# A change to a kernel

A Trainium2 kernel in raw Bass. Each change is traced through the code before it is run; then its result is given, and at the end why.

## The inputs

From the reference program:

~~~python
D_MODEL = 1024
BATCH = 1
SEQ = 1024
DEPTH = 1
N_META = 16
GRID_W = 64
HEAD_DIM = 64
N_Q_HEADS = 8
N_KV_HEADS = 2
GQA_GROUP = N_Q_HEADS // N_KV_HEADS
ATTN_WIDTH = N_Q_HEADS * HEAD_DIM
KV_WIDTH = N_KV_HEADS * HEAD_DIM
FOURIER_GROUPS = 8
FOURIER_GROUP_DIM = 64
FOURIER_WIDTH = FOURIER_GROUPS * FOURIER_GROUP_DIM
MIX_WIDTH = FOURIER_WIDTH + ATTN_WIDTH
IN_WIDTH = 2 * FOURIER_WIDTH + ATTN_WIDTH + 2 * KV_WIDTH + ATTN_WIDTH
SPLIT_POINTS = (FOURIER_WIDTH, 2 * FOURIER_WIDTH, 2 * FOURIER_WIDTH + ATTN_WIDTH,
                2 * FOURIER_WIDTH + ATTN_WIDTH + KV_WIDTH,
                2 * FOURIER_WIDTH + ATTN_WIDTH + 2 * KV_WIDTH)
Q_BLOCK = 128
ROPE_THETA = 10000.0
AXIS_ROT_DIM = HEAD_DIM // 2
AXIS_N_FREQ = AXIS_ROT_DIM // 2
EPS = 1e-6
PLE_DIM = 256
D_MIX = D_MODEL
RET_HEADS = 4
RET_HEAD_DIM = 128
RET_WIDTH = RET_HEADS * RET_HEAD_DIM
RET_CHUNK = 128
MLA_HEADS = 8
MLA_NOPE_DIM = 64
MLA_ROPE_DIM = 32
MLA_V_DIM = 64
MLA_Q_LORA = 384
def setup_inputs(seed=0):
    out = dict(first_inputs(seed))
    for name, value in second_inputs(seed + 1).items():
        if name != "x":
            out[name + "_2"] = value
    return out
def setup_inputs(seed=0):
    import zlib
    import numpy as np
    out = dict(_drawn_inputs(seed))
    spreads = {}
    factors = {'b_fmix': 3.725,
     'q_norm_g': 8.0,
     'k_norm_g': 8.0,
     'mla_q_norm_2': 7.703,
     'mla_kv_norm_2': 5.123,
     'ple_norm_2': 3.581,
     'b_ple_gate_2': 8.0,
     'ret_gn_w_2': 8.0}
    for name, (base, spread) in spreads.items():
        noise = np.random.default_rng([zlib.crc32(name.encode()), seed]).standard_normal(out[name].shape)
        drawn = base * np.exp(spread * noise) if base else spread * noise
        out[name] = __import__('jax').numpy.asarray(drawn.astype(out[name].dtype))
    for name, factor in factors.items():
        out[name] = (out[name] * factor).astype(out[name].dtype)
    return out
~~~

## The kernel

This version passes the check below. Parts that the changes do not touch are left out, as marked.

~~~python
from contextlib import ExitStack
import numpy as np
import concourse.bass as bass
from concourse import mybir
F32 = mybir.dt.float32
F32R = mybir.dt.float32r
BF16 = mybir.dt.bfloat16
I32 = mybir.dt.int32
ALU = mybir.AluOpType
ACT = mybir.ActivationFunctionType
AX = mybir.AxisListType
P = 128
T = 1024
# ... lines 14 to 56 left out
class Signal:
    def __init__(self, sem, step):
        self.sem, self.step, self.value, self.at, self.counted = sem, step, 0, {}, False
    def up(self, *names):
        self.value += self.step
        for n in names:
            assert not self.counted or self.at[n] == self.value, n
            self.at[n] = self.value
        return self.sem, self.step
    def on(self, name):
        return self.sem, self.at[name] if self.counted else self.at.get(name, self.step)
    def now(self):
        return self.sem, self.value
class Counting:
    def then_inc(self, sem, by):
        return self
    def wait_ge(self, sem, value):
        return self
# ... lines 75 to 78 left out
def two_block_kernel(nc, xT, pT, pos, slabs, cols, squares, rope1, dft, wf, cd, outT):
    with ExitStack() as ctx:
# ... lines 81 to 97 left out
        ONE = at("one", [P, 1], F32, 26.75)
# ... lines 99 to 107 left out
        Q1 = at("q1", [P, 4, T], F32, 121.25)
# ... lines 109 to 135 left out
        QST = [at(f"qst{j}", [P, T], F32R, (199, 101.25)[j]) for j in range(2)]
# ... lines 137 to 205 left out
        MUL, ADD, SUB, MAX = ALU.mult, ALU.add, ALU.subtract, ALU.max
        psum = signal("psum_written")
        acted = signal("act_written")
        vec = signal("dve_written")
        pooled = signal("pool_written")
# ... lines 211 to 235 left out
        def split_done(s):
            return (vec if on_vector(s) else pooled).on(("split", s))
# ... lines 238 to 256 left out
        def split(e, s):
# ... lines 258 to 261 left out
            e.tensor_tensor(WH[j][:, :], RAW[:, j, :], ONE[:, 0:1].to_broadcast([P, 1024]), MUL
                            ).then_inc(*pooled.up(("high", s)))
            e.wait_ge(*pooled.on(("high", s)))
            e.tensor_tensor(WL[j][:, :], RAW[:, j, :], WH[j][:, :], SUB).then_inc(*pooled.up(("split", s)))
# ... lines 266 to 270 left out
        def dve_split(e, s):
            j = s % 2
            e.wait_ge(*acted.on(("high", s)))
            e.tensor_tensor(WL[j][:, :], RAW[:, j, :], WH[j][:, :], SUB).then_inc(*vec.up(("split", s)))
# ... lines 275 to 281 left out
        def token_root(e, pair, n, w, name, meta=False, off=0):
            o = 18 * off
            t = e.activation(TOK[:, o:o + 8 * w], PS[pair][:, 0, 0:8 * w], ACT.Sqrt, scale=1.0 / n, bias=col("eps"))
            if meta:
                m = slice(o + 8 * w, o + 9 * w)
# ... lines 287 to 289 left out
        def token_reciprocal(e, w, name, meta=False, off=0):
            o = 18 * off
            t = e.reciprocal(TOK[:, o:o + 8 * w], TOK[:, o:o + 8 * w])
            if meta:
                m = slice(o + 8 * w, o + 9 * w)
                t = e.reciprocal(TOK[0:META, m], TOK[0:META, m])
            t.then_inc(*vec.up(name))
        def repeat(e, src, w, rb, name, meta=False):
            t = e.activation(rb.rearrange("p (c n) -> p c n", n=P // w),
                             src[:, 0:8 * w].unsqueeze(2).to_broadcast([P, 8 * w, P // w]), ACT.Copy)
            if meta:
                t = e.activation(RBM[0:META, :].rearrange("p (c n) -> p c n", n=P // w),
                                 src[0:META, 8 * w:9 * w].unsqueeze(2).to_broadcast([META, w, P // w]), ACT.Copy)
# ... lines 303 to 309 left out
        def place_all(e, pair, src, name, meta=None):
            for c in range(8):
                t = e.transpose(PS[pair][:, c // 4, (c % 4) * P:(c % 4) * P + P], src[:, c:c + 1].to_broadcast([P, P]),
                                SQC[:, 0, :])
            if meta is not None:
                t = e.transpose(PS[meta][:, 0, 0:META], src[0:META, 8:9].to_broadcast([META, P]),
# ... lines 316 to 331 left out
        def half_spread(e, pair, src, h, name):
            for c in range(4):
                t = e.transpose(PS[pair][:, h, c * P:c * P + P], src[:, 4 * h + c:4 * h + c + 1].to_broadcast([P, P]),
# ... lines 335 to 344 left out
        def x_low(kt):
            return (pooled if low_on_pool(kt) else vec).on(("x low", kt))
# ... lines 347 to 371 left out
        def dve_norm1(e):
# ... lines 373 to 383 left out
            for m in range(KT + 1):
# ... lines 385 to 390 left out
                if m >= 1 and not low_on_pool(m - 1):
                    e.wait_ge(*acted.on(("x high", m - 1)))
                    e.tensor_tensor(XL[:, m - 1, :], TMP[2 + (m - 1) % 2][:, :], XH[:, m - 1, :], SUB
                                    ).then_inc(*vec.up(("x low", m - 1)))
        def pool_norm1(e):
            e.memset(ONE[:, :], 1.0).then_inc(*pooled.up("one"))
            e.wait_ge(*pooled.on("one"))
            split(e, 0)
            split(e, 1)
            for m in range(KT):
                if low_on_pool(m):
                    e.wait_ge(*acted.on(("x high", m)))
                    e.tensor_tensor(XL[:, m, :], TMP[2 + m % 2][:, :], XH[:, m, :], SUB
                                    ).then_inc(*pooled.up(("x low", m)))
# ... lines 405 to 478 left out
        def dve_head_norm(e, j):
            pair, out = norm_pair[j], K1 if j == 0 else Q1[:, j - 1, :]
# ... lines 481 to 559 left out
        def dve_fold(e):
            e.wait_ge(*vec.on(("heads", 4)))
            e.tensor_tensor(FE[:, :, 0:NM], FT[:, :, 0:NM], FT[:, :, L:L - NM:-1], ADD)
            e.tensor_tensor(FO[:, :, 0:NM], FT[:, :, 0:NM], FT[:, :, L:L - NM:-1], SUB).then_inc(*vec.up("ft folded"))
# ... lines 564 to 567 left out
            for a in range(2):
                for h in range(2):
                    rows = slice(64 * h, 64 * h + 64)
# ... lines 571 to 583 left out
        def pe_fourier(e):
# ... lines 585 to 594 left out
            e.wait_ge(*landed["ct"].on("all"))
            e.wait_ge(*landed["st"].on("all"))
            for n in range(8):
                dt, h = divmod(n, 2)
                p = four_pair(MT5 + n)
                fourier_free(e, MT5 + n)
                c0, cn = h * (NL // 2), NL // 2
                for a, (G_, TB) in enumerate(((GA, CT), (GB, ST))):
                    for mt in range(MT5):
                        w = min(P, NM - mt * P)
                        t = e.matmul(PS[p][:, a, 0:cn], lhsT=G_[0:w, mt, dt * P:dt * P + P],
                                     rhs=TB[0:w, mt, c0:c0 + cn], start=mt == 0, stop=mt == MT5 - 1,
                                     skip_group_check=True)
                t.then_inc(*psum.up(("four", n)))
        def act_fourier(e):
            e.wait_ge(*vec.on(("gate", 7)))
            for mt in range(MT5):
                w = min(P, NM - mt * P)
                e.wait_ge(*psum.on(("mixed", mt)))
                e.activation(GA[0:w, mt, :], PS[four_pair(mt)][0:w, 0, :], ACT.Copy)
                e.activation(GB[0:w, mt, :], PS[four_pair(mt)][0:w, 1, :], ACT.Copy).then_inc(*acted.up(("mixed", mt)))
            for kv in range(2):
                mine, rest = slice(64 * kv, 64 * kv + 64), slice(64 - 64 * kv, 128 - 64 * kv)
                if kv == 0:
                    e.wait_ge(*vec.on(("heads", 0)))
                e.activation(KHH[kv][mine, :], K1[mine, :], ACT.Copy).then_inc(*acted.up(("k high", kv)))
                e.activation(KHH[kv][rest, :], K1[mine, :], ACT.Copy).then_inc(*acted.up(("k both", kv)))
            for n in range(8):
                cn = NL // 2
                e.wait_ge(*psum.on(("four", n)))
                if n >= 1:
                    e.wait_ge(*vec.on(("four", n - 1)))
                e.activation(QSB[:, 0:cn], PS[four_pair(MT5 + n)][:, 1, 0:cn], ACT.Copy
                             ).then_inc(*acted.up(("four", n)))
        def dve_fourier(e):
            for kv in range(2):
                mine, rest = slice(64 * kv, 64 * kv + 64), slice(64 - 64 * kv, 128 - 64 * kv)
                e.wait_ge(*acted.on(("k high", kv)))
                e.tensor_tensor(KLL[kv][mine, :], K1[mine, :], KHH[kv][mine, :], SUB)
                e.tensor_tensor(KLL[kv][rest, :], K1[mine, :], KHH[kv][mine, :], SUB).then_inc(*vec.up(("k low", kv)))
            for n in range(8):
                dt, h = divmod(n, 2)
                c0, cn = h * (NL // 2), NL // 2
                p = PS[four_pair(MT5 + n)]
                k0 = META - 1 if h == 0 else 0
                k1 = cn if h == 0 else cn - 1
                e.wait_ge(*acted.on(("four", n)))
                e.scalar_tensor_tensor(out=PSB[:, 0:cn], in0=p[:, 0, 0:cn], scalar=col("b_fmix", dt), in1=QSB[:, 0:cn],
                                       op0=ADD, op1=SUB).then_inc(*vec.up(("four minus", n)))
                r0 = c0 + 1 + k0 - META
                seg = GT[:, dt, r0:r0 + cn - k0]
                e.wait_ge(*vec.on(("four minus", n)))
                e.scalar_tensor_tensor(out=seg, in0=PSB[:, k0:cn], scalar=0.5, in1=seg, op0=MUL, op1=MUL)
                e.scalar_tensor_tensor(out=PSB[:, cn:2 * cn], in0=p[:, 0, 0:cn], scalar=col("b_fmix", dt),
                                       in1=QSB[:, 0:cn], op0=ADD, op1=ADD).then_inc(*vec.up(("four", n)))
                seg = GT[:, dt, T - (c0 + k1):T - (c0 + 1) + 1]
                e.wait_ge(*vec.on(("four", n)))
                e.scalar_tensor_tensor(out=seg, in0=PSB[:, cn + k1 - 1:cn - 1:-1], scalar=0.5, in1=seg,
                                       op0=MUL, op1=MUL).then_inc(*vec.up(("four gated", n)))
        NU, NG = 64, 16
        LAG, AHEAD = 3, 7
        MXM, NB, RSA, RSM, RI = (TINY[:, 4 * n:4 * n + 4] for n in range(1, 6))
        MXT = TINY[:, 24:32]
        scale1 = HD ** -0.5
        v_both = [PS[C][:, :, :].rearrange("p a (k c) -> p (a k) c", c=P)[:, :, 64 * kv:64 * kv + 64] for kv in range(2)]
        v_meta = [PS[Dp][0:2 * META, 0, 64 * kv:64 * kv + 64] for kv in range(2)]
        def pe_values_in(e):
            e.wait_ge(*vec.on(("four", 7)))
            for kt in range(8):
                e.transpose(PS[C][:, kt // 4, (kt % 4) * P:(kt % 4) * P + P], V1[:, kt * P:kt * P + P], SQC[:, 0, :])
            e.transpose(PS[Dp][0:2 * META, 0, 0:P], V1[:, T:L + META], SQC[:, 0, :]).then_inc(*psum.up("v turned"))
        def act_values_in(e):
            e.wait_ge(*psum.on("v turned"))
            e.wait_ge(*vec.on(("four gated", 7)))
            for kv in range(2):
                e.activation(VS1[kv][:, 0:8, 0:64], v_both[kv], ACT.Copy)
                e.activation(VS1[kv][0:2 * META, 8, 0:64], v_meta[kv], ACT.Copy).then_inc(*acted.up(("v high", kv)))
        def dve_values_in(e):
            e.wait_ge(*acted.on(("v high", 1)))
            for kv in range(2):
# ... lines 675 to 692 stand in the diff
                e.wait_ge(*acted.on(("meta s", g - 1)))
            for v in range(4):
                c0 = (4 * (g % 2) + v) * P
                o = PS[Dp][:, 0, v * META:v * META + META]
                e.matmul(o, lhsT=QST[s][:, c0:c0 + P], rhs=KHH[s][:, T:L], start=True, stop=False,
                         skip_group_check=True)
                t = e.matmul(o, lhsT=QST[s][:, c0:c0 + P], rhs=KLL[s][:, T:L], start=False, stop=True,
                             skip_group_check=True)
            t.then_inc(*psum.up(("meta s", g)))
        def pe_scores(e, u):
# ... lines 703 to 709 stand in the diff
                c = slice(h * HALF, h * HALF + HALF)
                e.matmul(PS[u % 2][:, h, :], lhsT=q, rhs=KHH[s][:, c], start=True, stop=False, skip_group_check=True)
                t = e.matmul(PS[u % 2][:, h, :], lhsT=q, rhs=KLL[s][:, c], start=False, stop=True,
                             skip_group_check=True)
            t.then_inc(*psum.up(("s", u)))
        def pe_turns(e, u):
            e.wait_ge(*pooled.on(("p", u)))
            for h in range(2):
                if u >= 1:
                    e.wait_ge(*vec.on(("p low", u - 1, h)))
                for kt in range(4):
                    c = (4 * h + kt) * P
                    t = e.transpose(PS[C][:, h, kt * P:kt * P + P], PB[u % 4][:, c:c + P], SQC[:, 0, :])
                t.then_inc(*psum.up(("turned", u, h)))
        def pe_meta_turn(e, g):
            e.wait_ge(*pooled.on(("meta parts", g)))
            e.wait_ge(*acted.on(("meta s", min(g + 2, NG - 1))))
            for x in range(4):
                t = e.transpose(PS[Dp][0:2 * META, 0, x * P:x * P + P], PMX[g % 2][:, x, :], SQC[:, 0, :])
            t.then_inc(*psum.up(("meta turned", g)))
        def pe_values(e, g, third):
            s = (g // 2) % 2
            for n in range(6 * third, min(6 * third + 6, 17)):
                kt, hl = divmod(n, 2)
                rows = slice(0, P) if kt < 8 else slice(0, 2 * META)
                rh = (PTH, PTL)[hl][g % 2][:, kt, :] if kt < 8 else PMT[:, :]
                if n == 0:
                    e.wait_ge(*vec.on(("p low", 4 * g + 3, 1)))
                    if g >= 1:
                        e.wait_ge(*vec.on(("out", g - 1)))
                if n == 16:
                    e.wait_ge(*acted.on(("meta turned", g)))
                t = e.matmul(PS[Dp][:, 1, :], lhsT=VS1[s][rows, kt, :], rhs=rh, start=n == 0, stop=n == 16,
                             skip_group_check=True)
            if third == 2:
                t.then_inc(*psum.up(("out", g)))
        def pe_attention(e):
            pe_values_in(e)
            e.wait_ge(*vec.on("v low"))
            e.wait_ge(*acted.on(("k both", 1)))
            pe_meta_scores(e, 0)
            pe_scores(e, 0)
            for u in range(NU + AHEAD):
                g, phase = divmod(u - AHEAD, 4)
                if g >= 0 and phase == 1:
                    pe_meta_turn(e, g)
                if 0 <= u - LAG < NU:
                    pe_turns(e, u - LAG)
                if u + 1 < NU:
                    pe_scores(e, u + 1)
                if g >= 0 and phase < 3:
                    pe_values(e, g, phase)
                if u % 4 == 1 and u < NU - 4:
                    pe_meta_scores(e, u // 4 + 1)
        def act_exps(e, u):
            v, g = u % 4, u // 4
            e.wait_ge(*vec.on(("bias", u)))
            if u >= 4:
                e.wait_ge(*psum.on(("turned", u - 4, 1)))
            e.activation(PB[v][:, :], both(u % 2), ACT.Exp, scale=scale1, bias=NB[:, v:v + 1],
                         accum_out=RSA[:, v:v + 1]).then_inc(*acted.up(("exp", u)))
            if v == 0 and g >= 2:
                e.wait_ge(*pooled.on(("meta parts", g - 2)))
            e.activation(PM[g % 2][:, v, :], SMC[:, g % 2, v * META:v * META + META], ACT.Exp, scale=scale1,
                         bias=NB[:, v:v + 1], accum_out=RSM[:, v:v + 1]).then_inc(*acted.up(("exps", u)))
        def act_parts(e, u):
            v, g = u % 4, u // 4
            for h in range(2):
                e.wait_ge(*psum.on(("turned", u, h)))
                if v == 0 and h == 0 and g >= 2:
                    e.wait_ge(*psum.on(("out", g - 2)))
                e.activation(PTH[g % 2][:, 4 * h:4 * h + 4, v * P:v * P + P],
                             PS[C][:, h, :].rearrange("p (k q) -> p k q", q=P), ACT.Copy
                             ).then_inc(*acted.up(("p high", u, h)))
        def act_meta_scores(e, g):
            e.wait_ge(*psum.on(("meta s", g)))
            if g >= 2:
                e.wait_ge(*vec.on(("meta max", g - 2)))
            e.activation(SMC[:, g % 2, :], PS[Dp][:, 0, 0:4 * META], ACT.Copy).then_inc(*acted.up(("meta s", g)))
        def act_attention(e):
            act_values_in(e)
            act_meta_scores(e, 0)
            for u in range(NU + AHEAD):
                g, phase = divmod(u - AHEAD, 4)
                if 0 <= u - LAG < NU:
                    act_parts(e, u - LAG)
                if u < NU:
                    act_exps(e, u)
                if g >= 0 and phase == 1:
                    e.wait_ge(*psum.on(("meta turned", g)))
                    if g >= 1:
                        e.wait_ge(*psum.on(("out", g - 1)))
                    e.activation(PMT[:, :], PS[Dp][0:2 * META, 0, :], ACT.Copy).then_inc(*acted.up(("meta turned", g)))
                if g >= 0 and phase == 3:
                    s = (g // 2) % 2
                    mine, rest = slice(64 * s, 64 * s + 64), slice(64 - 64 * s, 128 - 64 * s)
                    e.wait_ge(*psum.on(("out", g)))
                    if g >= 2:
                        e.wait_ge(*pooled.on(("gated", g - 2)))
                    e.activation(OT[g % 2][mine, :], PS[Dp][rest, 1, :], ACT.Copy).then_inc(*acted.up(("out low", g)))
                if u % 4 == 1 and u < NU - 4:
                    act_meta_scores(e, u // 4 + 1)
        def dve_meta_max(e, g):
            e.wait_ge(*acted.on(("meta s", g)))
            e.tensor_reduce(MXT[:, 4 * (g % 2):4 * (g % 2) + 4], SMC[:, g % 2, :].rearrange("p (a b) -> p a b", b=META),
                            AX.X, MAX).then_inc(*vec.up(("meta max", g)))
        def dve_maxima(e, u):
            v, g = u % 4, u // 4
            e.wait_ge(*psum.on(("s", u)))
            e.tensor_reduce(MXM[:, v:v + 1], both(u % 2), AX.X, MAX).then_inc(*vec.up(("max", u)))
            e.wait_ge(*vec.on(("max", u)))
            e.tensor_scalar(NB[:, v:v + 1], MXM[:, v:v + 1], MXT[:, 4 * (g % 2) + v:4 * (g % 2) + v + 1], -scale1,
                            MAX, MUL).then_inc(*vec.up(("bias", u)))
        def dve_norms(e, u):
            v = u % 4
            e.wait_ge(*acted.on(("exps", u)))
            e.tensor_scalar(RI[:, v:v + 1], RSA[:, v:v + 1], RSM[:, v:v + 1], 2.0, ADD, MUL
                            ).then_inc(*vec.up(("all sum", u)))
            e.wait_ge(*vec.on(("all sum", u)))
            e.reciprocal(RI[:, v:v + 1], RI[:, v:v + 1]).then_inc(*vec.up(("one over", u)))
        def dve_parts(e, u):
            v, g = u % 4, u // 4
            for h in range(2):
                e.wait_ge(*acted.on(("p high", u, h)))
                e.tensor_tensor(PTL[g % 2][:, 4 * h:4 * h + 4, v * P:v * P + P],
                                PS[C][:, h, :].rearrange("p (k q) -> p k q", q=P),
                                PTH[g % 2][:, 4 * h:4 * h + 4, v * P:v * P + P], SUB
                                ).then_inc(*vec.up(("p low", u, h)))
        def dve_outputs(e, g):
            s = (g // 2) % 2
            mine = slice(64 * s, 64 * s + 64)
            e.wait_ge(*acted.on(("out low", g)))
            e.tensor_tensor(OT[g % 2][mine, :], OT[g % 2][mine, :], PS[Dp][mine, 1, :], ADD
# ... lines 843 to 866 stand in the diff
                v, g = u % 4, u // 4
                if u < NU:
                    e.wait_ge(*vec.on(("one over", u)))
                    e.tensor_tensor(PB[v][:, :], PB[v][:, :], RI[:, v:v + 1].to_broadcast([P, T]), MUL)
                    e.tensor_tensor(PM[g % 2][:, v, :], PM[g % 2][:, v, :], RI[:, v:v + 1].to_broadcast([P, META]), MUL
# ... lines 872 to 877 stand in the diff
            if g >= 2:
                e.wait_ge(*psum.on(("meta turned", g - 2)))
            e.wait_ge(*pooled.on(("p", 4 * g + 3)))
            hi = PMS[g % 2][:, :, 0:META]
            e.tensor_tensor(hi, PM[g % 2][:, :, :], ONE[:, 0:1].unsqueeze(2).to_broadcast([P, 4, META]), MUL
                            ).then_inc(*pooled.up(("meta high", g)))
            e.wait_ge(*pooled.on(("meta high", g)))
            e.tensor_tensor(PMS[g % 2][:, :, META:2 * META], PM[g % 2][:, :, :], hi, SUB
                            ).then_inc(*pooled.up(("meta parts", g)))
        def pool_gate(e, g):
            tile, s, c0 = g // 4, (g // 2) % 2, (g % 2) * HALF
            mine = slice(64 * s, 64 * s + 64)
            seg = GT[mine, tile + 4, c0:c0 + HALF]
            e.wait_ge(*vec.on(("out", g)))
            e.wait_ge(*pooled.now())
            e.tensor_tensor(seg, OT[g % 2][mine, :], seg, MUL).then_inc(*pooled.up(("gated", g)))
            e.wait_ge(*pooled.now())
        def mh(kt, c, n):
            return MH[:, kt, c:c + n]
        def ml(kt, c, n):
            return ML[:, kt, c:c + n]
        def act_split_half(e, src, h, name):
            for m in range(KT):
                e.activation(half(MH[:, m, :], h), half(src[:, m, :], h), ACT.Copy).then_inc(*acted.up((name, "high", m, h)))
        def dve_split_half(e, src, h, name):
            for m in range(KT):
                e.wait_ge(*acted.on((name, "high", m, h)))
                e.tensor_tensor(half(ML[:, m, :], h), half(src[:, m, :], h), half(MH[:, m, :], h), SUB
                                ).then_inc(*vec.up((name, "low", m, h)))
        TWO_PI = 2 * np.pi
        C1 = 6.28125
        C2 = float(np.round((TWO_PI - C1) * 2 ** 21) / 2 ** 21)
        C3 = float(np.float32(TWO_PI - C1 - C2))
        MAGIC = float(3 << 22)
        PI_LO = float(np.nextafter(np.float32(np.pi), np.float32(0)))
        def dve_angles(e, inv, pi, ang, kround, red, name):
            e.tensor_scalar(ang, pi, col(inv), None, MUL).then_inc(*vec.up((name, 0)))
            e.wait_ge(*vec.on((name, 0)))
            e.tensor_scalar(kround, ang, 1.0 / TWO_PI, MAGIC, MUL, ADD).then_inc(*vec.up((name, 1)))
            e.wait_ge(*vec.on((name, 1)))
            e.tensor_scalar(kround, kround, MAGIC, None, SUB).then_inc(*vec.up((name, 2)))
            for n, c in enumerate((C1, C2, C3)):
                e.wait_ge(*vec.on((name, 2 + n)))
                e.scalar_tensor_tensor(out=red, in0=kround, scalar=-c, in1=ang if n == 0 else red, op0=MUL, op1=ADD
                                       ).then_inc(*vec.up((name, 3 + n)))
        def dve_angles_end(e, red, name):
            e.wait_ge(*vec.on((name, 5)))
            e.tensor_scalar(red, red, PI_LO, -PI_LO, ALU.min, MAX).then_inc(*vec.up((name, "red")))
        def act_table(e, CO, SI, ang, red, name):
            e.wait_ge(*vec.on((name, "red")))
            e.activation(SI[:, :], red, ACT.Sin).then_inc(*acted.up((name, "sin")))
            e.activation(ang, red, ACT.Abs).then_inc(*acted.up((name, "abs")))
            e.wait_ge(*acted.on((name, "abs")))
            e.activation(CO[:, :], ang, ACT.Sin, scale=-1.0, bias=col("halfpi")).then_inc(*acted.up((name, "cos")))
        def dve_table(e, SI, sgn, name):
            e.wait_ge(*acted.on((name, "cos")))
            e.tensor_scalar(SI[:, :], SI[:, :], col(sgn), None, MUL).then_inc(*vec.up((name, "table")))
        def pe_out1(e):
            for n in range(16):
                h, m = divmod(n, 8)
                if n >= 4:
                    e.wait_ge(*vec.on(("h1", n - 4)))
                project(e, S_OUT1 + n, full, mh, ml, [(quarter(n), h * HALF, HALF)], ("out1", n),
                        hi=lambda kt: acted.on(("mix1", "high", kt, h)), lo=lambda kt: vec.on(("mix1", "low", kt, h)))
                if n == 8:
                    pe_h_sums(e, 0)
                if n == 9:
                    pe_h_spread(e, 0)
            for h in range(2):
                for j, (pair, name) in enumerate(((A, "rk"), (B, "rv"))):
                    e.wait_ge(*vec.on(("h1", 12 + 2 * j + h)))
                    project(e, S_RET + j, full, mh, ml, [(PS[pair][:, h, :], h * HALF, HALF)],
                            (name, 0) if h else (name, "first half"), hi=lambda kt: acted.on(("n2 high", kt, h)),
                            lo=lambda kt: n2_low(kt, h), used=h == 1,
                            between={4: lambda: pe_h_sums(e, 1)} if h == 0 and j == 0 else None)
                    if h == 0 and j == 0:
                        pe_h_spread(e, 1)
        def pe_h_sums(e, h):
            e.wait_ge(*vec.on(("acc1", 8 * h + 7)))
            half_sums(e, C, ACC1, h, ("h sums1", h))
# ... lines 958 to 962 left out
        def act_out1(e):
            e.wait_ge(*pooled.on(("gated", NG - 1)))
# ... lines 965 to 969 left out
            for n in range(16):
                h, m = divmod(n, 8)
# ... lines 972 to 1006 left out
        def dve_out1(e):
            dve_split_half(e, GT, 0, "mix1")
            dve_split_half(e, GT, 1, "mix1")
            for n in range(16):
                h, m = divmod(n, 8)
# ... lines 1012 to 1072 left out
        def dve_n2_low(e, m, h):
            e.wait_ge(*acted.on(("n2 high", m, h)))
            e.tensor_tensor(half(ML[:, m, :], h), half(N1[m % 2], h), half(MH[:, m, :], h), SUB
# ... lines 1076 to 1169 left out
        def dve_retention(e, h):
# ... lines 1171 to 1191 left out
            e.tensor_tensor(chunks(RRAW[:, :]), chunks(RQ[:, :]), RX[:, h, :].unsqueeze(1).to_broadcast([P, NCH, CH]), MUL)
            e.wait_ge(*psum.on(("ret scores", h)))
            e.tensor_tensor(chunks(RT1[:, :]), PS[Dp][:, :, :].rearrange("p a (n c) -> p (a n) c", c=CH),
                            RX[:, h + 4, :].unsqueeze(1).to_broadcast([P, NCH, CH]), MUL
# ... lines 1196 to 1283 left out
        def dve_head_mean(e, n):
            e.wait_ge(*psum.on(("gn mean", n)))
            e.tensor_tensor(MX[:, n, :], MX[:, n, :], both(C), SUB).then_inc(*vec.up(("gn mean", n)))
# ... lines 1287 to 1293 left out
        def dve_latents(e):
# ... lines 1295 to 1322 left out
            for lo, cnt, name, pair, spr in ((0, 3, "mla_q", C, "q spread"), (3, 2, "mla_kv", Dp, "kv spread")):
                e.wait_ge(*psum.on(spr))
                for m in range(cnt + 1):
# ... lines 1326 to 1332 left out
                    if m >= 1:
                        e.wait_ge(*acted.on(("lat high", lo + m - 1)))
                        e.tensor_tensor(CNL[:, lo + m - 1, :], LL[(m - 1) % 2][:, :], CNH[:, lo + m - 1, :], SUB
# ... lines 1336 to 1341 left out
            for j in range(2):
                e.wait_ge(*acted.on(("kr high", j)))
                t = e.tensor_tensor(QKS[j][3][64:96, :], KRR[64:96, :], QKS[j][2][64:96, :], SUB)
# ... lines 1345 to 1393 left out
        def dve_key_parts(e, h):
            e.wait_ge(*acted.on(("k high2", h)))
            e.tensor_tensor(QKS[h % 2][3][0:64, :], MKV[0:64, :], QKS[h % 2][2][0:64, :], SUB
# ... lines 1397 to 1400 left out
        def dve_query_parts(e, h):
            e.wait_ge(*acted.on(("q high2", h)))
            e.tensor_tensor(QKS[h % 2][1][0:MQK, :], MQ[0:MQK, :], QKS[h % 2][0][0:MQK, :], SUB
# ... lines 1404 to 1417 left out
        def dve_mla_values(e, h):
            e.wait_ge(*acted.on(("v2", h)))
            e.tensor_tensor(VS2[h % 2][:, :, 64:128], v2_turned, VS2[h % 2][:, :, 0:64], SUB).then_inc(*vec.up(("v2", h)))
        def pe_mla_scores(e, U):
            h, u = divmod(U, 8)
# ... lines 1423 to 1431 left out
            for b in range((n + HALF - 1) // HALF):
                c = slice(b * HALF, min(n, b * HALF + HALF))
# ... lines 1434 to 1463 left out
        def pool_mla_norms(e, U):
            v, n = U % 4, U % 8 * P + P
            e.wait_ge(*vec.on(("mone over", U)))
            e.tensor_tensor(LPB[U % 8][:, 0:n], LPB[U % 8][:, 0:n], RI[:, v:v + 1].to_broadcast([P, n]), MUL
                            ).then_inc(*pooled.up(("mp", U)))
        def pe_mla_turns(e, U):
            h, u = divmod(U, 8)
            e.wait_ge(*pooled.on(("mp", U)))
# ... lines 1472 to 1490 left out
        def dve_mla_parts(e, U):
            u, v = U % 8, U % 4
            for b in range((u + 4) // 4):
                k0, k1 = 4 * b, min(4 * b + 4, u + 1)
                e.wait_ge(*acted.on(("lp high", U, b)))
                t = e.tensor_tensor(LTL[:, k0:k1, v * P:v * P + P],
                                    PS[C][:, b, 0:(k1 - k0) * P].rearrange("p (k q) -> p k q", q=P),
                                    LTH[:, k0:k1, v * P:v * P + P], SUB)
            t.then_inc(*vec.up(("lp low", U)))
        def pe_mla_out(e, U):
            h, u = divmod(U, 8)
# ... lines 1502 to 1513 left out
        def act_mla_out(e, U):
            h = U // 8
            mine, rest = slice(64 * (h % 2), 64 * (h % 2) + 64), slice(64 - 64 * (h % 2), 128 - 64 * (h % 2))
# ... lines 1517 to 1519 left out
            e.activation(MOT[mine, :], PS[Dp][rest, 1, :], ACT.Copy).then_inc(*acted.up(("mout", U)))
        def dve_mla_out(e, U):
            h, g = U // 8, U % 8 // 4
            mine = slice(64 * (h % 2), 64 * (h % 2) + 64)
            e.wait_ge(*acted.on(("mout", U)))
            e.tensor_tensor(MX[mine, 4 + h // 2, g * HALF:g * HALF + HALF], MOT[mine, :], PS[Dp][mine, 1, :], ADD
# ... lines 1526 to 1603 left out
        def pe_out2(e):
            for n in range(16):
                h, m = divmod(n, 8)
# ... lines 1607 to 1636 left out
        def act_out2(e):
# ... lines 1638 to 1642 left out
            for n in range(16):
                h, m = divmod(n, 8)
# ... lines 1645 to 1686 left out
        def dve_out2(e):
            dve_split_half(e, MX, 0, "mix2")
            dve_split_half(e, MX, 1, "mix2")
            for n in range(16):
                h, m = divmod(n, 8)
# ... lines 1692 to 1738 left out
        def dve_n3(e, m, h):
# ... lines 1740 to 1745 left out
            if m >= 1:
                e.wait_ge(*acted.on(("n3 high", m - 1, h)))
                e.tensor_tensor(half(ML[:, m - 1, :], h), half(N2[(m - 1) % 2], h), half(MH[:, m - 1, :], h), SUB
# ... lines 1749 to 1794 left out
        def dve_up(e, c):
            for m in range(2):
# ... lines 1797 to 1805 left out
                e.tensor_tensor(HBL[c % 2][:, m, :], HF[m][:, :], HBH[c % 2][:, m, :], SUB
# ... lines 1807 to 1821 left out
        def pe_down_last(e):
# ... lines 1823 to 1826 left out
            for n in range(16):
                h, m = divmod(n, 8)
# ... lines 1829 to 1863 left out
        def pe_end(e):
# ... lines 1865 to 1877 left out
            for n in range(16):
# ... lines 1879 to 1888 left out
                if n == 4:
                    e.wait_ge(*pooled.on(("e sum", KT - 1)))
# ... lines 1891 to 1894 left out
        def act_end(e):
            e.wait_ge(*psum.on(("up2", NCK - 1, 1)))
            load(e, "p", PR[:, :, :], pT.rearrange("a p t -> p a t"))
            for n in range(16):
                h, m = divmod(n, 8)
# ... lines 1900 to 1927 left out
            for m in range(KT):
                if m == 0:
                    e.wait_ge(*vec.on(("hidden low", NCK - 1, 1)))
                if m >= 3:
                    e.wait_ge(*pooled.on(("e sum", m - 2)))
# ... lines 1933 to 1963 left out
        def dve_h3(e, m, h):
# ... lines 1965 to 1971 left out
            if m >= 1:
                e.wait_ge(*acted.on(("h3 high", m - 1, h)))
                e.tensor_tensor(half(GL[:, m - 1, :], h), half(H[:, m - 1, :], h), half(GH[:, m - 1, :], h), SUB
                                ).then_inc(*vec.up(("h3 low", m - 1, h)))
        def dve_end(e):
            e.tensor_scalar(TINY[:, 40:48], COLS[:, COL["b_ple"]:COL["b_ple"] + 8], 0.5, None, MUL).then_inc(*vec.up("b half"))
            for n in range(16):
                h, m = divmod(n, 8)
# ... lines 1980 to 1986 left out
                if n in (3, 4):
                    e.wait_ge(*acted.on(("p high", n - 3)))
                    e.tensor_tensor(PL[:, n - 3, :], PR[:, n - 3, :], PH[:, n - 3, :], SUB
# ... lines 1990 to 2035 left out
        def pool_end(e):
            for m in range(1, 8):
                e.wait_ge(*acted.on(("e sq", m)))
                if m >= 2:
                    e.wait_ge(*pooled.on(("e sum", m - 1)))
                e.tensor_tensor(HF[1][:, :], HF[1][:, :], E2[m % 2][:, :], ADD).then_inc(*pooled.up(("e sum", m)))
# ... lines 2042 to 2176 left out
    vec = {"zeta": zeta, "gch": gch, "inv_ret": inv_ret[:, None], "inv_mla": inv_mla[:, None],
           "sgn_ret": half[:, None], "sgn_mla": sgn_mla[:, None], "eps": np.full((P, 1), EPS),
           "halfpi": np.full((P, 1), np.pi / 2)}
# ... lines 2180 to 2229 left out
    sq, rope1, dft, cd, vec = shape_constants()
# ... lines 2231 to 2256 left out
~~~

## The check

Each version is built for the chip and then run in the instruction-level simulator with its race detector on. The run must end, and the outputs must be finite and agree with the reference within bounds. A version can fail by a data race, a semaphore race, a deadlock, NaN or inf, wrong values, a read of memory that it has not written, or a refusal by the build. The simulator fills memory that was never written with NaN and refuses most reads of bytes that still belong to an earlier tile.

## Change 1, to the kernel above

~~~diff
--- before.py
+++ after.py
@@ -675,18 +675,31 @@
                 e.tensor_tensor(VS1[kv][:, 0:8, 64:128], v_both[kv], VS1[kv][:, 0:8, 0:64], SUB)
                 t = e.tensor_tensor(VS1[kv][0:2 * META, 8, 64:128], v_meta[kv], VS1[kv][0:2 * META, 8, 0:64], SUB)
             t.then_inc(*vec.up("v low"))
-        def dve_stage(e, n):
+        def dve_stage_first(e):
+            e.tensor_scalar(QST[0][0:64, :], Q1[0:64, 0, :], 1.0, None, MUL).then_inc(*vec.up(("q high", 0)))
+            e.wait_ge(*vec.on(("q high", 0)))
+            e.tensor_tensor(QST[0][64:128, :], Q1[0:64, 0, :], QST[0][0:64, :], SUB).then_inc(*vec.up(("q", 0)))
+        def pool_stage_high(e, n):
             tile, s = divmod(n, 2)
-            mine, rest = slice(64 * s, 64 * s + 64), slice(64 - 64 * s, 128 - 64 * s)
+            mine = slice(64 * s, 64 * s + 64)
             if n >= 2:
                 e.wait_ge(*psum.on(("s", 8 * n - 9)))
                 e.wait_ge(*psum.on(("meta s", 2 * n - 3)))
-            e.tensor_scalar(QST[s][mine, :], Q1[mine, tile, :], 1.0, None, MUL).then_inc(*vec.up(("q high", n)))
-            e.wait_ge(*vec.on(("q high", n)))
-            e.tensor_tensor(QST[s][rest, :], Q1[mine, tile, :], QST[s][mine, :], SUB).then_inc(*vec.up(("q", n)))
+            e.wait_ge(*pooled.now())
+            e.tensor_tensor(QST[s][mine, :], Q1[mine, tile, :], ONE[mine, 0:1].to_broadcast([64, T]), MUL
+                            ).then_inc(*pooled.up(("q high", n)))
+            e.wait_ge(*pooled.now())
+        def pool_stage_low(e, n):
+            tile, s = divmod(n, 2)
+            mine, rest = slice(64 * s, 64 * s + 64), slice(64 - 64 * s, 128 - 64 * s)
+            e.wait_ge(*pooled.now())
+            e.tensor_tensor(QST[s][rest, :], Q1[mine, tile, :], QST[s][mine, :], SUB).then_inc(*pooled.up(("q", n)))
+            e.wait_ge(*pooled.now())
+        def staged(n):
+            return (pooled if n else vec).on(("q", n))
         def pe_meta_scores(e, g):
             s = (g // 2) % 2
-            e.wait_ge(*vec.on(("q", g // 2)))
+            e.wait_ge(*staged(g // 2))
             if g >= 3:
                 e.wait_ge(*acted.on(("meta turned", g - 3)))
             elif g >= 1:
@@ -703,7 +716,7 @@
             s, qt = (u // 8) % 2, u % 8
             q = QST[s][:, qt * P:qt * P + P]
             if qt == 0:
-                e.wait_ge(*vec.on(("q", u // 8)))
+                e.wait_ge(*staged(u // 8))
             if u >= 2:
                 e.wait_ge(*acted.on(("exp", u - 2)))
             for h in range(2):
@@ -843,24 +856,21 @@
                             ).then_inc(*vec.up(("out", g)))
         def dve_attention(e):
             dve_values_in(e)
-            dve_stage(e, 0)
+            dve_stage_first(e)
             dve_meta_max(e, 0)
             for u in range(NU + AHEAD):
                 g, phase = divmod(u - AHEAD, 4)
-                if u < NU and u % 16 == 5:
-                    dve_stage(e, 2 * (u // 16) + 1)
-                if u < NU - 16 and u % 16 == 13:
-                    dve_stage(e, 2 * (u // 16) + 2)
                 if u < NU:
                     dve_maxima(e, u)
                 if 0 <= u - 1 < NU:
                     dve_norms(e, u - 1)
+                if g >= 1 and phase == 0:
+                    dve_outputs(e, g - 1)
+                if u % 4 == 2 and u < NU - 4:
+                    dve_meta_max(e, u // 4 + 1)
                 if 0 <= u - LAG < NU:
                     dve_parts(e, u - LAG)
-                if g >= 0 and phase == 3:
-                    dve_outputs(e, g)
-                if u % 4 == 1 and u < NU - 4:
-                    dve_meta_max(e, u // 4 + 1)
+            dve_outputs(e, NG - 1)
         def pool_attention(e):
             e.wait_ge(*vec.on("v low"))
             for u in range(NU + AHEAD + 1):
@@ -872,6 +882,10 @@
                                     ).then_inc(*pooled.up(("p", u)))
                 if u < NU and v == 3:
                     pool_meta_parts(e, g)
+                if u < NU and u % 8 == 4 and u < NU - 8:
+                    pool_stage_high(e, u // 8 + 1)
+                if u < NU and u % 8 == 6 and u < NU - 8:
+                    pool_stage_low(e, u // 8 + 1)
                 if u >= AHEAD + 4 and (u - AHEAD) % 4 == 0:
                     pool_gate(e, (u - AHEAD) // 4 - 1)
         def pool_meta_parts(e, g):
~~~

### Trace

1. The diff, hunk by hunk.
   - `dve_stage` is removed. `dve_stage_first` (VectorE, stage 0), `pool_stage_high`, `pool_stage_low` (GpSimd, stages 1 to 7) and `staged(n)` are added. They touch QST[0/1], Q1, ONE, and the semaphores vec, pooled and psum.
   - `pe_meta_scores` and `pe_scores` wait on `staged(...)` instead of vec "q".
   - `dve_attention`: stage calls go; `dve_outputs` moves from phase 3 of g to phase 0 of the next g, before `dve_parts`, with a tail call; `dve_meta_max` moves from u%4==1 to u%4==2, also before `dve_parts`.
   - `pool_attention`: stage high at u%8==4, stage low at u%8==6, both for u < 56.

2. Stage indices. High at u = 4, 12, ..., 52 gives n = 1..7; low at u = 6, ..., 54 gives n = 1..7. With stage 0 on VectorE, all eight stages (64 scores / 8) exist once. `staged(0)` names vec, `staged(1..7)` pooled, matching the `up` calls. Counts are complete.

3. Operand legality. GpSimd reads Q1 (F32, SBUF), ONE and QST and writes QST (SBUF, F32R); no PSUM. `ONE[mine, 0:1].to_broadcast([64, T])` matches 64 x 1024, and ONE is set in `pool_norm1`. ONE's bytes at 26.75 remain used by the unchanged `pool_meta_parts` in this phase. F32R output on GpSimd: `split` writes WH, whose dtype is not printed, but the subtraction into QST is arithmetic identical to that of the old VectorE line. Does a multiply by 1.0 on GpSimd round to F32R as VectorE's does? The low part is Q1 minus the stored high, so any rounding is compensated. The rest-half output at a different start partition (64 in, 0 out) existed on VectorE; on GpSimd core k owns 16 partitions, so a write to another quadrant is a new form. The Trainium skill does not state a rule against input and output starting at different partitions there. `pool_gate` uses the same `mine` for all operands, so it sets no precedent. The two inputs, Q1[mine] and QST[s][mine], share a start. This stays a small risk.

4. Does the low part read the high across cores safely? `pool_stage_low` begins with `e.wait_ge(*pooled.now())`, and `pool_stage_high` ends with the same wait, so the high has completed. Pool instructions at u=5 and u=6 come between, but the wait covers them. The low reads Q1[mine], unchanged.

5. WAR on QST[s] for n >= 2. High n waits psum "s" 8n-9 and "meta s" 2n-3. For n=2: s at 7, meta 1. Tile n-2=0 was read by scores u 0..7 and meta groups 0..1; both end at those values. For n=7: scores 40..47, 8*7-9=47; meta groups 10, 11, 2*7-3=11. The waits are exact. Low has no such wait, but follows on the same engine after it. QST[1] for n=1 has no psum wait. Its bytes at 101.25 KiB to 105.25 may belong to an earlier tenant, whose placement is in omitted lines.

6. What ordered n=1 previously? VectorE at u=5, after `bias` of u=4, which waited psum "s" 4. Now GpSimd at u=4 has passed vec "one over" 4, which follows acted "exps" 4, hence psum "s" 4 and prior PE work. It also follows vec counts for everything VectorE did earlier. GpSimd's own earlier work is covered by pooled.now(). The transitive cover is at least as strong. Q1 reads: Q1 was written by VectorE before vec "heads", older than "one over".

7. Signal semantics: pooled values are a single running counter; `up` is called in GpSimd program order, which is the counted order. With `pooled.now()`, the counting pass and the second pass must agree: `now` uses the value at that point, with the counting pass's dummy waits. pool_gate already uses it. Is completion on `pooled` monotone with several Pool instructions in flight? For a wait on a middle count, the stage instructions are fenced on both sides. In `("p", u)`, two tensor_tensors precede one increment, unchanged. A `pool_meta_parts` wait on ("p", 4g+3) sits at u%4==3, not disturbed.

8. Deadlock, GpSimd against PE. Stage high 2 at GpSimd u=12 waits psum "s" 7 and meta 1. PE issues score 7 at loop u=6, meta 1 at u=1. Score 12 was already needed for "one over" 12, so both have passed. High n at u = 8n-4 needs s 8n-9: passed. Meta 2n-3 is issued by PE at u = 4(2n-4)+1 = 8n-15: earlier.
   PE needs stage n at `pe_scores(8n)`, in loop u=8n-1, and meta 2n, issued at u where u//4+1=2n and u%4==1: u = 8n-3. So PE waits at loop u=8n-3 for stage low n. GpSimd issues low at u=8n-2, after normalising p of 8n-2, which needs "exps" 8n-2, needing scores 8n-2. PE issues scores u+1 at loop u: at loop 8n-3 `pe_scores(e, 8n-2)` precedes `pe_meta_scores` in the same body. So score 8n-2 is issued before PE blocks. This is the tight spot.

9. Run it for n=1. PE at loop 5: turns(2), scores(6), values if any, then meta_scores(2) waits on pooled ("q",1). GpSimd u=6 needs vec "one over" 6. VectorE: maxima(6) at loop 6, norms(6) at loop 7. ACT: exps(6) at loop 6; then VectorE loop 7 runs `dve_maxima(7)` BEFORE `dve_norms(6)`. maxima(7) waits psum "s" 7, which PE issues at loop 6, after loop 5's meta_scores(2). PE is blocked at meta_scores(2) until low 1, which needs "one over" 6, which needs VectorE past maxima(7), which needs score 7.

10. Is the cycle real? Check each link. PE loop 5: 5%4==1 and 5<60, so `pe_meta_scores(e, 2)`, s = 1, `staged(1)` = pooled ("q",1). Its increment comes in `pool_stage_low(e, 1)` at GpSimd u=6. The pool loop body waits `vec.on(("one over", u))` for u=6 ahead of it; the printed context shows `v, g = u % 4, u // 4` inside the loop and the "p" work before the stage calls. VectorE issues "one over" 6 in `dve_norms(e, u - 1)` with u=7, after `dve_maxima(e, 7)`, which begins `e.wait_ge(*psum.on(("s", 7)))`. PE issues `pe_scores(7)` at loop u=6 (`pe_scores(e, u + 1)`), after loop 5. VectorE and PE streams run in program order. Every link stands.

11. Could the pooled count reach ("q",1) by other increments? All pooled increments in this phase are on GpSimd itself, stuck at u=6. Could the wait ("one over", 6) be met otherwise? The vec counter is raised only by VectorE, stuck at maxima(7). ACT also stops: loop 5 `act_meta_scores(2)` waits psum "meta s" 2, which PE has not issued, so exps(6) at ACT loop 6 never starts either. That second link alone closes a shorter cycle: PE meta 2 -> GpSimd low 1 -> "one over" 6 -> "exps" 6 -> ACT behind `act_meta_scores(e, 2)` -> PE.

12. Remaining places. The moved `dve_meta_max` at u%4==2 still precedes maxima of the next group (g=1 at u=2, maxima at 4). `dve_outputs(g-1)` at phase 0 of g falls at u=4g+7, after ACT's "out low" issue at u=4g+6; PE's `pe_values(g, 0)` waits "out" g-1 and comes after `pe_scores(u+1)`, so VectorE can pass maxima there. No fault is needed from these.

13. Weighing. The cycle in steps 9 to 11 depends on no timing and is met at the first stage handed to GpSimd. The partition shift in step 3 is only a possible refusal. The forecast is that the run stops with PE, ACT, VectorE and GpSimd waiting on each other.

Verdict before the run: it deadlocks (chance of passing: 4 in 100).

### Result

The version deadlocked.

~~~text
DeadlockException: Deadlock detected!
simulate(): machine quiescent with 20 timeline(s) still parked — deadlock:
  core 0 I-16099: parked on SemWait { wait: SyncWait { sync_type: semaphore, id: 101, ant_name: Some("act_written"), wait_mode: sem_ge_imm, wait_value: Some(87), wait_reg: None }, receive_overhead_ns: 7 }
  core 0 I-265: parked on SemWait { wait: SyncWait { sync_type: semaphore, id: 102, ant_name: Some("dve_written"), wait_mode: sem_ge_imm, wait_value: Some(522), wait_reg: None }, receive_overhead_ns: 0 }
  core 0 I-3070: parked on SemWait { wait: SyncWait { sync_type: semaphore, id: 102, ant_name: Some("dve_written"), wait_mode: sem_ge_imm, wait_value: Some(129), wait_reg: None }, receive_overhead_ns: 35 }
[cut]
~~~

## Trying a fix

Steps 9 to 11 found the cycle. `act_written` at 87 and `dve_written` at 522 and 129 are parked waits; the cut message names no engine. `pool_stage_low` must need at most "one over" 8n-3, the last one reachable while PE waits for stage n.

~~~diff
--- before.py
+++ after.py
@@ -885,5 +885,5 @@
                 if u < NU and u % 8 == 4 and u < NU - 8:
                     pool_stage_high(e, u // 8 + 1)
-                if u < NU and u % 8 == 6 and u < NU - 8:
+                if u < NU and u % 8 == 5 and u < NU - 8:
                     pool_stage_low(e, u // 8 + 1)
                 if u >= AHEAD + 4 and (u - AHEAD) % 4 == 0:
~~~

Low n now follows "one over" 8n-3. VectorE raises that after `dve_maxima(8n-2)`, whose scores PE issues before `pe_meta_scores(2n)`, and before its own `dve_meta_max(2n)`; ACT's exps 8n-3 precede `act_meta_scores(2n)`. Stage indices, counts and fences stay the same. The order has no spare iteration, and a race or the shifted partitions on GpSimd could have been hidden by the deadlock, but the printed waits cover them, so a pass is likely. Chance of passing: 84 in 100.

The patched version passed the check.

The run confirms that taking the low stage at `u % 8 == 5` ends the deadlock and that no second fault stops the check; the patched version was not run on a chip. It cures the fault and adds no wait. The change stays whole, but GpSimd now normalises one score tile, not two, between `pool_stage_high` and `pool_stage_low`. The try says too much in "the printed waits cover them": a wait does not decide whether GpSimd may write the shifted partitions, and which earlier tenant held the bytes of QST[1] before stage 1's write is in left-out lines. For both there is only the pass in the check.

## Why change 1 failed

The rule comes from the code: each stream waits in program order, so work that a blocked consumer waits for must not need anything that the consumer, or an engine held up behind it, has still to issue.

In the first kernel `dve_stage` for stage 1 ran at u=5 ahead of `dve_maxima(5)` and needed no score later than score 4. A chip would hang too, since the Trainium skill's page on debugging hangs lists unsatisfiable semaphore waits as a cause; not run.

The trace in hindsight. The forecast was right and the cause was found. Step 11's shorter cycle decided it, but with VectorE's wait for "meta s" 2 in `dve_meta_max(2)` in place of its link through "exps" 6.

Step 11 is false in "stuck at maxima(7)": `dve_meta_max(2)` at u=6 comes first and waits for "meta s" 2, so VectorE stops in loop 6. The link through score 7 in steps 9 and 10 is a true dependency, but VectorE never reaches it.

Step 5 left QST[1]'s earlier tenant to left-out lines. The patched version keeps the partition-shifted GpSimd subtraction of step 3, so that doubt is settled for the build and simulator, not the chip.

To carry over. When work moves to an engine whose loop waits on late results of trip u, trace which trip its consumer blocks in, and whether any engine behind that consumer must still produce those results.
